# A change to a kernel

A Trainium2 kernel in Tile for eight cores. Each change is traced through the code before it is run; then its result is given, and at the end why.

## The inputs

From the reference program:

~~~python
D_MODEL = 1024
BATCH = 1
SEQ = 1024
DEPTH = 1
HEAD_DIM = 64
ATTN_HEADS = D_MODEL // 2 // HEAD_DIM
RWKV_HEADS = D_MODEL // 2 // HEAD_DIM
ATTN_WIDTH = ATTN_HEADS * HEAD_DIM
RWKV_WIDTH = RWKV_HEADS * HEAD_DIM
ATTN_BRANCHES = ((128, 1), (512, 4), (2048, 16))
DECAY_LORA = 64
AAA_LORA = 64
GATE_LORA = 128
RWKV_PROJ = 3 * RWKV_WIDTH + DECAY_LORA + AAA_LORA + GATE_LORA
IN_PROJ = 3 * ATTN_WIDTH + RWKV_PROJ
D_FF = 4 * D_MODEL
NORM_EPS = 1e-6
GN_EPS = HEAD_DIM * 1e-5
NEG_INF = -1e30
kernel_name = 'hybrid_dilated_attn_rwkv7_encoder'
_first_inputs = setup_float32
~~~

The reference program's inputs, by name, type and shape, before any split over the cores:

~~~text
x: bfloat16 [1, 1024, 1024]
ln1_g: bfloat16 [1, 1024]
w_in: bfloat16 [1, 1024, 3328]
q_norm_g: bfloat16 [1, 64]
k_norm_g: bfloat16 [1, 64]
tshift_prev: bfloat16 [1, 1792]
tshift_next: bfloat16 [1, 1792]
rwkv_w0: bfloat16 [1, 2, 512]
rwkv_w2: bfloat16 [1, 2, 64, 512]
rwkv_a0: bfloat16 [1, 2, 512]
rwkv_a2: bfloat16 [1, 2, 64, 512]
rwkv_g2: bfloat16 [1, 128, 512]
rwkv_k_k: bfloat16 [1, 512]
rwkv_k_a: bfloat16 [1, 512]
rwkv_r_k: bfloat16 [1, 8, 64]
rwkv_gn_w: bfloat16 [1, 512]
rwkv_gn_b: bfloat16 [1, 512]
w_out: bfloat16 [1, 1024, 1024]
ln2_g: bfloat16 [1, 1024]
w_up: bfloat16 [1, 1024, 4096]
w_down: bfloat16 [1, 4096, 1024]
~~~

## The kernel

This version passes the check below. Parts that the changes do not touch are left out, as marked.

~~~python
import numpy as np
import ml_dtypes
import concourse.bass as bass
import concourse.tile as tile
from concourse import mybir
from concourse.kernels.custom_comms.mesh import tile_mesh_allgather_device, tile_mesh_alltoall_device
DT = mybir.dt
BF, F32 = DT.bfloat16, DT.float32
AF = mybir.ActivationFunctionType
ALU = mybir.AluOpType
AX = mybir.AxisListType
GROUPS = [list(range(8))]
ALL = ("core_a", "core_b", "hbm")
DECAY = float(np.exp(-0.5))
W = 144
NEG = -1e30
def input_shard_spec():
    return {
        "rwkv_w0": (None, None, ALL),
        "rwkv_w2": (None, None, None, ALL),
        "rwkv_a0": (None, None, ALL),
        "rwkv_a2": (None, None, None, ALL),
# ... lines 23 to 29 left out
def _bf(a):
    return np.ascontiguousarray(np.asarray(a, np.float32)).astype(ml_dtypes.bfloat16)
def _tables():
# ... lines 33 to 42 left out
    same = (s // 64) == (u // 64)
# ... lines 44 to 47 left out
    i2 = np.vstack([np.eye(64), np.eye(64)])
# ... lines 49 to 63 left out
    L = np.where(Cn > 0, np.log(np.maximum(Cn, 1)), NEG)
# ... lines 65 to 68 left out
def kernel(tc, ins, outs):
    from contextlib import ExitStack
    nc = tc.nc
    V, S, G, PE = nc.vector, nc.scalar, nc.gpsimd, nc.tensor
# ... lines 73 to 77 left out
    NOSYNC = mybir.DependencyInfo(mybir.DependencyClass.NoSync, mybir.DependencyReason.DATA)
    SYNC = mybir.DependencyInfo(mybir.DependencyClass.Sync, mybir.DependencyReason.DATA)
    def after(m, q, kind=NOSYNC):
        tc.add_manual_dep(m.ins, q.ins.name, kind, reason="order")
        return m
# ... lines 83 to 99 left out
    H = (slice(0, 64), slice(64, 128))
    al = slice(0, 128)
    with ExitStack() as st:
# ... lines 103 to 105 left out
        ma = mst.enter_context(tc.sbuf_pool(name="midA", bufs=1))
        est = ExitStack()
        ep = est.enter_context(tc.sbuf_pool(name="early", bufs=1))
        pk = st.enter_context(tc.psum_pool(name="pk", bufs=4))
        def bk(name, shape=(128, 512), dt=F32):
            return pk.tile(list(shape), dt, name=name, tag="bk")
        def pa(tag, name, shape, dt=F32):
            return pk.tile(list(shape), dt, name=name, tag=tag, bufs=1)
        cb = cp.tile([128, cb_np.shape[1]], BF, name="cb")
        nc.scalar.dma_start(out=cb[:, 0:128], in_=cb_d[:, 0:128])
        xv = ins["x"][0].rearrange("(j p) d -> p j d", p=128)
        xt = [ep.tile([128, 1024], BF, name=f"x{j}") for j in range(8)]
        nc.scalar.dma_start(out=xt[0][:], in_=xv[:, 0, :])
        g1 = cp.tile([128, 16], BF, name="g1")
        nc.scalar.dma_start(out=g1[:, 0:8], in_=ins["ln1_g"][0].rearrange("(k p) -> p k", p=128))
        cols = cp.tile([128, 16], BF, name="cols")
        V.memset(cols[:], 0.0)
        tsv = (ins["tshift_prev"][0], ins["tshift_next"][0])
        colL = cp.tile([128, 4], BF, name="colL")
        for i in range(2):
            nc.scalar.dma_start(out=colL[:, 2 * i:2 * i + 2], in_=tsv[i][1536:1792].rearrange("(a p) -> p a", p=128))
        wi = wp.tile([128, 8, 640], BF, name="wi", tag="wi")
# ... lines 128 to 130 left out
        x_sb = cp.tile([128, 1024], BF, name="x_sb")
        nc.sync.dma_start(out=x_sb[:], in_=ins["x"][0][bass.ds(pid * 128, 128)])
        xe = ep.tile([2, 1024], BF, name="xe")
        em = ep.tile([2, 1], BF, name="em")
        nc.sync.dma_start(out=xe[0:1], in_=ins["x"][0][bass.ds((pid * 128 + 1023) % 1024, 1)])
        nc.sync.dma_start(out=xe[1:2], in_=ins["x"][0][bass.ds((pid * 128 + 128) % 1024, 1)])
        nc.sync.dma_start(out=em[:], in_=e_d[bass.ds(pid, 1)].rearrange("a p -> p a"))
        def hcol(dst, base):
            return nc.sync.dma_start(out=wi[:, :, dst:dst + 64], in_=wv[:, :, bass.ds(pid * 64 + base, 64)])
        for j in (1, 2, 3):
# ... lines 141 to 148 left out
        w2a = cp.tile([64, 2, 64], BF, name="w2a")
        w0r = cp.tile([1, 128], BF, name="w0r")
        a2t = cp.tile([128, 2, 64], BF, name="a2t")
        G.dma_start(out=w2a[:], in_=ins["rwkv_w2"][0].rearrange("d k c -> k d c"))
        G.dma_start(out=w0r[:], in_=ins["rwkv_w0"][0].rearrange("d c -> (d c)").unsqueeze(0))
        G.dma_start(out=a2t[64:128], in_=ins["rwkv_a2"][0].rearrange("d k c -> k d c"))
        G.dma_start(out=cols[:, 8:9], in_=ins["rwkv_a0"][0].rearrange("d c -> (d c)").unsqueeze(1))
# ... lines 156 to 158 left out
        bias = ma.tile([128, 2240], BF, name="bias")
# ... lines 160 to 164 left out
        i2 = cb[:, 960:1024]
        ones = cb[:, 1024:1152]
        eps = cp.tile([128, 4], F32, name="eps")
# ... lines 168 to 170 left out
        colf = cp.tile([128, 16], F32, name="colf")
        c0 = cp.tile([128, 4], F32, name="c0")
        diag = cp.tile([128, 4, 3, 128], BF, name="diag")
        last_sig = [None]
        def act_l(m):
            if last_sig[0] is not None:
                after(m, last_sig[0])
            return m
        def rsqrt(out, in_, tmp, scale, e):
            n = out.shape[0]
            act_l(S.activation(tmp, in_, AF.Ln, bias=eps[0:n, e:e + 1], scale=scale))
            return act_l(S.activation(out, tmp, AF.Exp, scale=-0.5))
# ... lines 183 to 195 left out
        E = mybir.EngineType
        man = ExitStack()
        man.enter_context(tc.manual_schedule(engines={E.PE, E.Activation, E.DVE, E.Pool}))
        NE = "natural_log_exp_and_others"
        g1f = ep.tile([128, 8], F32, name="g1f")
        ss = ep.tile([128, 3, 2], F32, name="ss")
        V.memset(ss[:, 0, :], 1.0)
        hl = ep.tile([128, 2, 2], BF, name="hl")
        mine = ep.tile([128, 258], BF, name="mine")
        lora = ma.tile([128, 8, 258], BF, name="lora", tag="lora")
        junk = ep.tile([128, 1024], BF, name="junk")
        junkE = ep.tile([2, 1024], F32, name="junkE")
        xTo = ep.tile([128, 8, 130], BF, name="xTo")
        xT = wp.tile([128, 8, 1024], BF, name="xT", tag="xT")
        rstdB = ma.tile([128, 1024], F32, name="rstdB")
        tags = ("so", "sx", "pT", "op")
        tp_ = [[bk(f"tp0{i}", (128, 2, 512), BF) for i in range(4)], None]
        def xtr(j):
            if j == 4:
                tp_[1] = [pa(tags[i], f"tp1{i}", (128, 2, 512), BF) for i in range(4)]
            for k in range(8):
                PE.transpose(tp_[j // 4][k // 2][:, k % 2, 128 * (j % 4):128 * (j % 4) + 128], xt[j][:, 128 * k:128 * k + 128], ident)
        def xev(half):
            for k in range(8):
                o = xT[:, k, 512 * half:512 + 512 * half]
                i = tp_[half][k // 2][:, k % 2, :]
                if k % 3 == 2:
                    S.activation(o, i, AF.Copy, scale=g1f[:, k:k + 1])
                else:
                    V.tensor_scalar(out=o, in0=i, scalar1=g1f[:, k:k + 1], scalar2=None, op0=ALU.mult)
# ... lines 226 to 240 left out
        V.tensor_scalar(out=ss[0:2, 2, 1:2], in0=ss[0:2, 2, 1:2], scalar1=em[:], scalar2=None, op0=ALU.mult)
        V.tensor_copy(hl[:, 0, :], ss[:, 2, :])
        V.tensor_tensor(out=hl[:, 1, :], in0=ss[:, 2, :], in1=hl[:, 0, :], op=ALU.subtract)
# ... lines 244 to 256 left out
        rbS = ep.tile([128, 130], F32, name="rbS")
        S.copy(rbS[:], rbo[:])
        uL = ep.tile([128, 2, 130], BF, name="uL")
        V.tensor_tensor(out=uL[:], in0=lps[:], in1=rbS[:].unsqueeze(1).to_broadcast([128, 2, 130]), op=ALU.mult)
# ... lines 261 to 269 left out
        for dst, base in ((384, 2560), (448, 1024)):
            after(hcol(dst, base), msg, SYNC)
        after(nc.sync.dma_start(out=cb[:, 128:], in_=cb_d[:, 128:]), msg, SYNC)
        after(hcol(512, 0), msg, SYNC)
        after(hcol(576, 512), msg, SYNC)
        after(nc.sync.dma_start(out=bias[:], in_=b_d[bass.ds(pid, 1)].rearrange("a p f -> (a p) f")), msg, SYNC)
# ... lines 276 to 278 left out
        g2t = cp.tile([128, 64], BF, name="g2t")
        G.dma_start(out=g2t[:], in_=ins["rwkv_g2"][0])
        gnb = cp.tile([128, 2, 64], BF, name="gnb")
        G.dma_start(out=gnb[:, 0, :], in_=ins["rwkv_gn_w"][0].partition_broadcast(128))
        G.dma_start(out=gnb[:, 1, :], in_=ins["rwkv_gn_b"][0].partition_broadcast(128))
        G.dma_start(out=g1[:, 8:16], in_=ins["ln2_g"][0].rearrange("(k p) -> p k", p=128))
# ... lines 285 to 290 left out
        def proj(c, name, hh, tag=None):
            ps = pa(tag, f"{name}{hh}", (128, 512)) if tag else bk(f"{name}{hh}")
            for k in range(8):
                PE.matmul(ps[:], wi[:, k, c:c + 128], xT[:, k, 512 * hh:512 + 512 * hh], start=(k == 0), stop=(k == 7))
            return ps
        U = {}
        def evac_u(g, ps, hh):
            V.tensor_tensor(out=U[g][:, 1 + 512 * hh:513 + 512 * hh], in0=ps[:], in1=rstdB[:, 512 * hh:512 + 512 * hh], op=ALU.mult)
        def proj_u(g, c, hh, tag=None):
            if hh == 0:
                U[g] = ma.tile([128, 1026], BF, name=f"U{g}")
                V.memset(U[g][:, 0:1], 0.0)
                V.memset(U[g][:, 1025:1026], 0.0)
            return proj(c, f"pj{g}", hh, tag)
# ... lines 305 to 315 left out
        oneka = cp.tile([128, 1], F32, name="oneka")
        V.tensor_scalar(out=oneka[:], in0=colf[:, 10:11], scalar1=-1.0, scalar2=1.0, op0=ALU.mult, op1=ALU.add)
        def shift(g, rows, name, M=128):
            ts = [bk(f"{name}{hh}") for hh in range(2)]
            for hh in range(2):
                for i, o in ((0, 1), (1, 0), (2, 2)):
                    PE.matmul(ts[hh][0:M, :], diag[rows, g, i, 0:M], U[g][rows, o + 512 * hh:o + 512 * hh + 512], start=(i == 0), stop=(i == 2))
            return ts
# ... lines 324 to 327 left out
        sig = ma.tile([128, 8, 128], BF, name="sig", tag="sig")
        af = ma.tile([128, 1024], BF, name="af", tag="af")
# ... lines 330 to 349 left out
        kr = ma.tile([128, 1024], BF, name="kr", tag="kr")
        sq = ma.tile([64, 1024], BF, name="sq", tag="sq")
        ff = ma.tile([128, 1024], BF, name="ff", tag="ff")
        kt = ma.tile([128, 1024], BF, name="kt")
# ... lines 354 to 357 left out
        eL = ma.tile([128, 1024], BF, name="eL", tag="eL")
        eN = ma.tile([128, 1024], BF, name="eN", tag="eN")
        eP = ma.tile([128, 1024], BF, name="eP", tag="eP")
        eh = ma.tile([128, 16], F32, name="eh")
# ... lines 362 to 376 left out
        rnt = ma.tile([128, 8], F32, name="rnt")
        rnc = ma.tile([128, 8], BF, name="rnc")
# ... lines 379 to 385 left out
        cq = lambda q: slice(8 * q, 8 * q + 8)
        AR = ma.tile([128, 16, 2, 64], BF, name="AR")
        kk = ma.tile([128, 1024], BF, name="kk", tag="bA")
        bb = ma.tile([128, 1024], BF, name="bb", tag="bB")
        be = ma.tile([128, 16, 64], BF, name="be")
        ka = ma.tile([128, 16, 64], BF, name="ka")
        rkt = ma.tile([128, 1024], BF, name="rkt")
        for q in range(2):
            G.tensor_tensor(out=ka[:, cq(q), :], in0=c8(hv(kt, q)), in1=c8(hv(eN, q)), op=ALU.mult)
        for q in range(2):
            V.tensor_tensor(out=hv(kk, q), in0=hv(kr, q), in1=rk_[q][:].rearrange("p a b -> p (a b)"), op=ALU.mult)
            V.tensor_tensor(out=AR[:, cq(q), 0, :], in0=c8(hv(kk, q)), in1=c8(hv(eP, q)), op=ALU.mult)
            V.tensor_tensor(out=hv(bb, q), in0=hv(kk, q), in1=hv(af, q), op=ALU.mult)
            V.tensor_tensor(out=be[:, cq(q), :], in0=c8(hv(bb, q)), in1=c8(hv(eN, q)), op=ALU.mult)
        est.close()
        mp = mst.enter_context(tc.sbuf_pool(name="mid", bufs=1))
        tp = mst.enter_context(tc.sbuf_pool(name="att", bufs=1))
        t2 = mst.enter_context(tc.sbuf_pool(name="att2", bufs=2))
        def prod(name, lhs, rhs, n=64, c0_=0, add=None):
            h = 512 // n
            ts = [bk(f"{name}_{i}", [128, h, n]) for i in range(2)]
            def mm(i, d, c):
                cc = c0_ + i * h + c
                r = []
                ext = add is not None and i == 1
                r.append(lambda: PE.matmul(ts[i][H[d], c, :], lhs(d, cc), rhs(d, cc), start=True, stop=not ext))
                if ext:
                    r.append(lambda: PE.matmul(ts[i][H[d], c, :], ident[H[d], H[d]], add(d, cc), start=False, stop=True))
                return r
            A = [f for c in range(h) for i, d in ((0, 0), (1, 1)) for f in mm(i, d, c)]
            B = [f for c in range(h) for i, d in ((0, 1), (1, 0)) for f in mm(i, d, c)]
            return ts, A, B
        def tprod(name, src):
            ts = [bk(f"{name}_{i}", [128, 8, 64], BF) for i in range(2)]
            def mm(i, d, c):
                return lambda: PE.transpose(ts[i][H[d], c, :], src(d, 8 * i + c), ident[H[d], H[d]])
            return ts, [mm(i, d, c) for c in range(8) for i, d in ((0, 0), (1, 1))], [mm(i, d, c) for c in range(8) for i, d in ((0, 1), (1, 0))]
        def go(*ps):
            phases([f for p in ps for f in p[1]], [f for p in ps for f in p[2]])
            return [p[0] for p in ps]
        def vcopy(dst, ts, h=8):
            V.tensor_copy(dst[:, 0:h, :], ts[0][:])
            S.copy(dst[:, h:2 * h, :], ts[1][:])
        V2 = ma.tile([128, 16, 64], BF, name="V2")
        Ab = mp.tile([128, 16, 128], BF, name="Ab")
        Ak = ma.tile([128, 16, 128], BF, name="Ak", tag="lora")
        RR = mp.tile([128, 16, 2, 64], BF, name="RR")
        bt = ma.tile([128, 16, 64], BF, name="bt", tag="af")
        kT_ = ma.tile([128, 16, 64], BF, name="kT_", tag="eP")
        Bm = ma.tile([128, 16, 64], BF, name="Bm", tag="sig")
        TT = ma.tile([128, 16, 64], BF, name="TT0", tag="eN")
        qraw = ma.tile([128, 1024], F32, name="qraw")
        rS = mp.tile([128, 1024], BF, name="rS")
        gt = mp.tile([128, 8, 64], BF, name="gt")
        e2 = ma.tile([128, 16], F32, name="e2")
        cat = cp.tile([128, 1024], BF, name="cat")
        mA = maskA.unsqueeze(1).to_broadcast([128, 4, 128])
        mAh = lambda u: maskA[:, 64 * u:64 * u + 64].unsqueeze(1).to_broadcast([128, 8, 64])
        mB = maskB.unsqueeze(1).to_broadcast([128, 8, 64])
        ARr = lambda d, c: AR[H[d], c].rearrange("p a t -> p (a t)")
        at_ = lambda d, c: AR[H[d], c, 0, :]
        be_ = lambda d, c: be[H[d], c, :]
        Pn = lambda d, c: Bm[H[d], c, :]
        Pt = lambda d, c: Ab[H[d], c, 0:64]
        def qkevac(q, ps):
            V.tensor_tensor(out=hv(qraw, q), in0=ps[:], in1=rstdB[:, 512 * q:512 + 512 * q], op=ALU.mult)
        wo = wp.tile([128, 8, 1024], BF, name="wo")
        wuA = [wp.tile([128, 8, 512], BF, name=f"wu{q}") for q in range(5)]
        wuv = ins["w_up"][0].rearrange("(k p) n -> p k n", p=128)
        after(nc.sync.dma_start(out=wo[0:64], in_=ins["w_out"][0, 0:512].rearrange("(r p) n -> p r n", p=64)), zm, SYNC)
        after(nc.sync.dma_start(out=wo[64:128], in_=ins["w_out"][0, 512:1024].rearrange("(r p) n -> p r n", p=64)), zm, SYNC)
# ... lines 457 to 459 left out
        qsq = tp.tile([128, 1024], BF, name="qsq")
        qrn = tp.tile([128, 1024], F32, name="qrn")
        qT = tp.tile([64, 4, 256], BF, name="qT")
        kT = tp.tile([64, 4, 256], BF, name="kT")
        vown = tp.tile([128, 8, 64], BF, name="vown")
        voth = tp.tile([72, 8, 2, 64], BF, name="voth")
        qkg = cp.tile([64, 3], F32, name="qkg")
        (abt, bmt) = go(prod("ab", be_, at_), prod("bm", at_, be_))
        qkevac(0, pq[0])
        S.activation(hv(qsq, 0), hv(qraw, 0), AF.Square)
        evac_u(3, pj31, 1)
        qkevac(1, pq[1])
        S.activation(hv(qsq, 1), hv(qraw, 1), AF.Square)
        V.tensor_tensor(out=Ab[:, 0:8, 0:64], in0=abt[0][:], in1=mAh(0), op=ALU.mult)
        V.tensor_tensor(out=Bm[:, 0:8, :], in0=bmt[0][:], in1=mB, op=ALU.mult)
        V.tensor_tensor(out=Ab[:, 8:16, 0:64], in0=abt[1][:], in1=mAh(0), op=ALU.mult)
        V.tensor_tensor(out=Bm[:, 8:16, :], in0=bmt[1][:], in1=mB, op=ALU.mult)
        r_ps = [pa("pT", "r_ps0", (128, 512)), pa("sx", "r_ps1", (128, 512))]
        wb = [r_ps[1]]
        def warm(n):
            for _ in range(n):
                PE.matmul(wb[-1][:, 256:512], ident, cb[:, 320:576], start=True, stop=True)
        warm(6)
        sqk = [pa("so", "sqk0", (128, 512)), pa("op", "sqk1", (128, 512))]
        for q in range(2):
            for i, o in ((0, 1), (1, 0), (2, 2)):
                PE.matmul(r_ps[q][:], diag[H[0], 2, i, :], U[2][H[0], o + 512 * q:o + 512 * q + 512], start=(i == 0), stop=(i == 2))
            S.copy(hv(rS, q), r_ps[q][:])
            G.tensor_tensor(out=AR[:, cq(q), 1, :], in0=c8(hv(rS, q)), in1=c8(hv(eL, q)), op=ALU.mult)
            PE.matmul(sqk[q][:], onesbd, hv(qsq, q), start=True, stop=True)
        for q in range(2):
            G.tensor_tensor(out=hv(rkt, q), in0=hv(rS, q), in1=hv(kt, q), op=ALU.mult)
            rsqrt(hv(qrn, q), sqk[q][:], hv(qrn, q), 1.0 / 64, 0)
        V.tensor_copy(qkg[:, 0:2], cols[0:64, 12:14])
        V.tensor_scalar(out=qkg[:, 2:3], in0=qkg[:, 0:1], scalar1=qkg[:, 1:2], scalar2=0.125, op0=ALU.mult, op1=ALU.mult)
        def qkT(hh):
            pv = lambda a, b: a.rearrange("p (s r) -> p s r", r=4)[b, 128 * hh:128 * hh + 128, :]
            o = lambda t: t[:, :, 128 * hh:128 * hh + 128].rearrange("p r s -> p s r")
            V.tensor_tensor(out=o(kT), in0=pv(qraw, H[1]), in1=pv(qrn, H[1]), op=ALU.mult)
            V.scalar_tensor_tensor(out=o(qT), in0=pv(qraw, H[0]), scalar=qkg[:, 2:3], in1=pv(qrn, H[0]), op0=ALU.mult, op1=ALU.mult)
        t5 = wp.tile([128, 8, 640], BF, name="wu5", tag="wi")
        nc.sync.dma_start(out=t5[:, :, 0:512], in_=wuv[:, :, 2560:3072])
        t67 = wp.tile([128, 8, 1024], BF, name="wu67", tag="xT")
        nc.sync.dma_start(out=t67[:], in_=wuv[:, :, 3072:4096])
        wu.extend([lambda k, q: t5[:, k, 128 * q:128 * q + 128], lambda k, q: t67[:, k, 128 * q:128 * q + 128], lambda k, q: t67[:, k, 512 + 128 * q:640 + 128 * q]])
        def s_tr(nm, src, dst):
            def mm():
                (ts,) = go(tprod("tr" + nm, src))
                def ev():
                    V.tensor_copy(dst[:, 0:8, :], ts[0][:])
                    S.copy(dst[:, 8:16, :], ts[1][:])
                return ev
            return mm
        def s_ak(q):
            def mm():
                (ts,) = go(prod(f"ak{q}", lambda d, c: ka[H[d], c, :], ARr, n=128, c0_=8 * q))
                def ev():
                    for i in range(2):
                        o = Ak[:, 8 * q + 4 * i:8 * q + 4 * i + 4, :]
                        S.copy(o, ts[i][:])
                        G.tensor_tensor(out=o, in0=o, in1=mA, op=ALU.mult)
                return ev
            return mm
        def s_v(q):
            def mm():
                vp = pa("op", f"vp{q}", (128, 8, 64))
                for c in range(8):
                    for d in range(2):
                        for i, o in ((0, 1), (1, 0), (2, 2)):
                            cc = 64 * (8 * q + c) + o
                            PE.matmul(vp[H[d], c, :], U[3][0:64, cc:cc + 64], diag[0:64, 3, i, 0:64], start=(i == 0), stop=(i == 2))
                return lambda: S.copy(V2[:, cq(q), :], vp[:])
            return mm
        def s_ar():
            (ts,) = go(prod("ar", be_, lambda d, c: AR[H[d], c, 1, :]))
            def ev():
                V.tensor_tensor(out=Ab[:, 0:8, 64:128], in0=ts[0][:], in1=mAh(1), op=ALU.mult)
                o = Ab[:, 8:16, 64:128]
                S.copy(o, ts[1][:])
                G.tensor_tensor(out=o, in0=o, in1=mAh(1), op=ALU.mult)
            return ev
        def s_akv():
            (ts,) = go(prod("akv", lambda d, c: Ak[H[d], c, 0:64], lambda d, c: V2[H[d], c, :]))
            def ev():
                V.tensor_copy(RR[:, 0:8, 1, :], ts[0][:])
                S.copy(RR[:, 8:16, 1, :], ts[1][:])
            return ev
        sides = [[s_tr("at", at_, RR[:, :, 0, :]), s_tr("bt", be_, bt[:])],
                 [s_tr("kt", lambda d, c: ka[H[d], c, :], kT_[:]), s_v(0)],
                 [s_v(1), s_ak(0)],
                 [s_ak(1), s_ar],
                 [s_akv]]
        gw = {}
        def gate0():
            bon_ps = pa("op", "bon", (128, 8))
            for b in range(8):
                PE.matmul(bon_ps[:, b:b + 1], rkt[:, 128 * b:128 * b + 128], cols[:, 11:12], start=True, stop=True)
            gw["bon"] = mp.tile([128, 8], F32, name="bon")
            V.tensor_copy(gw["bon"][:], bon_ps[:])
            gw["vc"] = pa("op", "vc", (128, 8, 64))
        def gate1(u):
            for b in range(4 * u, 4 * u + 4):
                for i, o in ((0, 1), (1, 0), (2, 2)):
                    PE.matmul(gw["vc"][:, b, :], U[3][0:64, o + 128 * b:o + 128 * b + 128], diag[0:64, 3, i, 0:64], start=(i == 0), stop=(i == 2))
        def gate2():
            pre = mp.tile([128, 8, 64], F32, name="pre")
            V.tensor_tensor(out=pre[:], in0=gw["vc"][:], in1=gw["bon"][:].unsqueeze(2).to_broadcast([128, 8, 64]), op=ALU.mult)
            gw[0] = gwg = mp.tile([128, 8, 64], BF, name="gwg")
            G.tensor_tensor(out=gwg[:], in0=gt[:], in1=gnb[:, 0:1, :].to_broadcast([128, 8, 64]), op=ALU.mult)
            gw[1] = preb = mp.tile([128, 8, 64], BF, name="preb")
            G.tensor_tensor(out=preb[:], in0=pre[:], in1=gnb[:, 1:2, :].to_broadcast([128, 8, 64]), op=ALU.add)
            G.tensor_tensor(out=preb[:], in0=preb[:], in1=gt[:], op=ALU.mult)
        b_own = bias[:, 0:512].rearrange("p (h f) -> p h f", h=2)
        b_oth = bias[:, 512:2240].rearrange("p (h d f) -> p h d f", h=2, d=6)
        lsum = tp.tile([128, 8], F32, name="lsum")
        on = tp.tile([128, 8, 64], BF, name="on")
        W_, banks = {}, {}
        others = lambda r: [q for q in range(4) if q != r]
        def scores(i):
            banks[i] = sx = pa("sx", f"sx{i}", [128, 512])
            if i == 8:
                return
            r, h = divmod(i, 2)
            lo_ = 0 if h == 0 else 112
            so = pa("so", f"so{i}", [128, 512])
            wb.append(so)
            qq = qT[:, r, 128 * h:128 * h + 128]
            PE.matmul(so[:, 0:256], qq, kT[:, r, :], start=True, stop=True)
            for u, q in enumerate(others(r)):
                PE.matmul(sx[:, W * u:W * u + W], qq, kT[:, q, lo_:lo_ + W], start=True, stop=True)
            W_["s", i] = so, sx
        def softmax(i):
            r, h = divmod(i, 2)
            so, sx = W_["s", i]
            sb = t2.tile([128, 688], F32, name=f"sb{i}", tag="sb")
            mx = t2.tile([128, 3], F32, name=f"mx{i}", tag="mx")
            V.tensor_tensor_reduce(out=sb[:, 0:256], in0=so[:, 0:256], in1=b_own[:, h, :], scale=1.0, scalar=-3e38, op0=ALU.add, op1=ALU.max, accum_out=mx[:, 0:1])
            W_["sb", i] = sb, mx
        def softmax2(i):
            r, h = divmod(i, 2)
            so, sx = W_["s", i]
            sb, mx = W_["sb", i]
            V.tensor_tensor_reduce(out=sb[:, 256:688], in0=sx[:, 0:432], in1=b_oth[:, h, 3 - r:6 - r, :].rearrange("p d f -> p (d f)"), scale=1.0, scalar=-3e38, op0=ALU.add, op1=ALU.max, accum_out=mx[:, 1:2])
            V.tensor_scalar(out=mx[:, 2:3], in0=mx[:, 0:1], scalar1=mx[:, 1:2], scalar2=-1.0, op0=ALU.max, op1=ALU.mult)
            pe_ = t2.tile([128, 688], BF, name=f"pe{i}", tag="pe")
            act_l(S.activation(pe_[:], sb[:], AF.Exp, bias=mx[:, 2:3], accum_out=lsum[:, i:i + 1]))
            W_["pe", i] = pe_
        def ptr(i, u):
            pe_ = W_["pe", i]
            if u == 0:
                W_["pT", i] = pa("pT", f"pT{i}", [128, 8, 128], BF)
                for b in range(2):
                    PE.transpose(W_["pT", i][:, b, :], pe_[:, 128 * b:128 * b + 128], ident)
            for b in ((0, 1), (2, 3, 4, 5))[u]:
                PE.transpose(W_["pT", i][0:72, 2 + b, :], pe_[:, 256 + 72 * b:256 + 72 * b + 72], ident)
        def ptev(i):
            pT = W_["pT", i]
            pts = t2.tile([128, 8, 128], BF, name=f"pts{i}", tag="pts")
            S.copy(pts[:, 0:2, :], pT[:, 0:2, :])
            V.tensor_copy(pts[0:72, 2:8, :], pT[0:72, 2:8, :])
            W_["pts", i] = pts
        def pv_(i):
            r, h = divmod(i, 2)
            pts = W_["pts", i]
            op_ = banks[i + 1][:, 432:496]
            for b in range(2):
                PE.matmul(op_, pts[:, b, :], vown[:, 2 * r + b, :], start=(b == 0), stop=False)
            for b in range(6):
                PE.matmul(op_, pts[0:72, 2 + b, :], voth[:, 2 * others(r)[b // 2] + h, b % 2, :], start=False, stop=(b == 5))
        def onev(i):
            op_ = banks[i + 1][:, 432:496]
            rl = t2.tile([128, 1], F32, name=f"rl{i}", tag="rl")
            V.reciprocal(rl[:], lsum[:, i:i + 1])
            S.activation(on[:, i, :], op_, AF.Copy, scale=rl[:])
        def o_tr(h):
            oT_ = W_["oT", h] = pa("pT", f"oT{h}", [128, 4, 128], BF)
            for r in range(4):
                PE.transpose(oT_[0:64, r, :], on[:, 2 * r + h, :], ident)
        def o_ev(h):
            V.tensor_copy(cat[0:64, 512 * h:512 * h + 512].rearrange("c (p r) -> c r p", r=4), W_["oT", h][0:64, :, :])
        V.memset(e2[:], 0.0)
        def tt(lev):
            oT, Pk = TT, Pn
            return prod(f"tt{lev}", Pk, lambda d, c: oT[H[d], c, :], add=lambda d, c: oT[H[d], c, :])
        def ttev(lev, ts):
            nonlocal_TT = ma.tile([128, 16, 64], BF, name=f"TT{lev + 1}", tag=("eL", "eN")[lev % 2])
            V.tensor_tensor(out=nonlocal_TT[:, 0:8, :], in0=ts[0][:], in1=TT[:, 0:8, :], op=ALU.add)
            S.copy(nonlocal_TT[:, 8:16, :], ts[1][:])
            return nonlocal_TT
        def newP(lev):
            return ma.tile([128, 16, 64], BF, name=f"P{lev}", tag=("bA", "bB")[lev % 2])
        def evPT(lev, ts):
            t = mp.tile([128, 16, 64], BF, name=f"PT{lev}", tag="PT", bufs=2)
            S.copy(t[:, 0:8, :], ts[0][:])
            V.tensor_copy(t[:, 8:16, :], ts[1][:])
            return lambda d, c: t[H[d], c, :]
        of = lambda t: lambda d, c: t[H[d], c, :]
        tsP, tsT = go(prod("p0", Pt, Pn), prod("pt0", Pn, Pt))
        P = newP(0)
        vcopy(P[:], tsP)
        V.tensor_tensor(out=TT[:], in0=i2.unsqueeze(1).to_broadcast([128, 16, 64]), in1=Ab[:, :, 0:64], op=ALU.subtract)
        Pt = evPT(0, tsT)
        Pn = of(P)
        gps_ = pa("sx", "g_ps", (128, 8, 64))
        for b in range(8):
            PE.matmul(gps_[:, b, :], lora[:, b, 128:256], g2t[:], start=True, stop=True)
        S.copy(gt[:], gps_[:])
        vo_ps = pa("pT", "vo", [128, 8, 64], BF)
        vx_ps = pa("so", "vx", [72, 16, 64], BF)
        uv = U[3][64:128, 1:1025].rearrange("p (s r) -> p s r", r=4)
        for r in range(4):
            for h in range(2):
                i = 2 * r + h
                PE.transpose(vo_ps[:, i, :], uv[:, 128 * h:128 * h + 128, r], ident[64:128, 64:128])
                for b in range(2):
                    s0_ = (0 if h == 0 else 112) + 72 * b
                    PE.transpose(vx_ps[:, 2 * i + b, :], uv[:, s0_:s0_ + 72, r], ident[64:128, 64:128])
        S.copy(vown[:], vo_ps[:])
        qkT(0)
        for lev in range(5):
            i = lev - 1
            nxt = [prod(f"p{lev + 1}", Pt, Pn)] if lev < 4 else []
            tsTT, *tsP = go(tt(lev), *nxt)
            if lev > 1:
                ptr(i - 1, 0)
                ptr(i - 1, 1)
            TTn = ttev(lev, tsTT)
            if lev < 4:
                P = newP(lev + 1)
                vcopy(P[:], tsP[0])
                if lev < 3:
                    (tsT,) = go(prod(f"pt{lev + 1}", Pn, Pt))
            TT = TTn
            if lev > 1:
                ptev(i - 1)
            ev1 = sides[lev][0]()
            if i >= 0:
                scores(i)
                warm(3)
            if lev > 1:
                pv_(i - 1)
            if lev < 3:
                Pt = evPT(lev + 1, tsT)
            Pn = of(P)
            ev1()
            for f in sides[lev][1:]:
                f()()
            if lev == 0:
                V.tensor_copy(voth[:].rearrange("p a c b -> p (a c) b"), vx_ps[:])
                qkT(1)
            if i >= 0:
                softmax(i)
            if lev > 1:
                onev(i - 1)
            if i >= 0:
                softmax2(i)
                warm(2)
        V.tensor_tensor(out=e2[0:64, 0:15], in0=eh[0:64, 0:15], in1=eh[0:64, 1:16], op=ALU.mult)
        V.tensor_tensor(out=e2[64:128, 1:16], in0=eh[64:128, 1:16], in1=eh[64:128, 0:15], op=ALU.mult)
        Xn = mp.tile([128, 16, 128], BF, name="Xn")
        tsx = go(*[prod(f"x{q}", lambda d, c: TT[H[d], c, :], lambda d, c: RR[H[d], c].rearrange("p a t -> p (a t)"), n=128, c0_=8 * q) for q in range(2)])
        ptr(3, 0)
        ptr(3, 1)
        for q in range(2):
            V.tensor_scalar_mul(Xn[:, 8 * q:8 * q + 4, :], tsx[q][0][:], -1.0)
            S.activation(Xn[:, 8 * q + 4:8 * q + 8, :], tsx[q][1][:], AF.Copy, scale=-1.0)
        ptev(3)
        scores(4)
        warm(5)
        MT = ma.tile([128, 16, 64], BF, name="MT", tag="sq")
        (ts,) = go(prod("mt", lambda d, c: Xn[H[d], c, 0:64], lambda d, c: bt[H[d], c, :], add=lambda d, c: i2[H[d], :]))
        V.tensor_tensor(out=MT[:, 0:8, :], in0=ts[0][:], in1=i2.unsqueeze(1).to_broadcast([128, 8, 64]), op=ALU.add)
        S.copy(MT[:, 8:16, :], ts[1][:])
        softmax(4)
        pv_(3)
        warm(3)
        onev(3)
        gps = [bk(f"gps{i}", [128, 8, 64]) for i in range(2)]
        opened = {}
        def into(key, *a, **kw):
            m = PE.matmul(*a, start=key not in opened, skip_group_check=True, **kw)
            if key in opened:
                after(m, opened[key])
            else:
                opened[key] = m
            return m
        def gmm(i, d, c):
            o = gps[i][H[d], c, :]
            cc = 8 * i + c
            if cc == (15 if d == 0 else 0):
                return []
            stop = cc == (0 if d == 0 else 15)
            return [lambda: into(("g", i, d), o, kT_[H[d], cc, :], V2[H[d], cc, :], stop=False),
                    lambda: into(("g", i, d), o, bt[H[d], cc, :], Xn[H[d], cc, 64:128], stop=stop)]
        phases([f for c in range(8) for i, d in ((0, 0), (1, 1)) for f in gmm(i, d, c)],
               [f for c in range(8) for i, d in ((0, 1), (1, 0)) for f in gmm(i, d, c)])
        softmax2(4)
        warm(4)
        Hs = ma.tile([128, 16, 64], BF, name="Hs", tag="ff")
        V.memset(Hs[0:64, 0, :], 0.0)
        V.memset(Hs[64:128, 15, :], 0.0)
        QT = ma.tile([128, 16, 64], BF, name="QT", tag="kr")
        yp = None
        def ymm(u):
            for c in (2 * u, 2 * u + 1):
                o = yp[64 * (c % 2):64 * (c % 2) + 64, c // 2, :]
                into(("y", c % 2), o, Ak[:, c, 64:128], V2[:, c, :], stop=False)
                into(("y", c % 2), o, Ab[:, c, 64:128], Xn[:, c, 64:128], stop=False)
        from functools import partial as F
        T0, T1, TE = (lambda i: F(ptr, i, 0)), (lambda i: F(ptr, i, 1)), (lambda i: F(ptev, i))
        SC, SA, SB, PV, ON, Y = [(lambda fn: lambda i: F(fn, i))(fn) for fn in (scores, softmax, softmax2, pv_, onev, ymm)]
        steps = [[F(gate0)], [T0(4), T1(4), TE(4)], [SC(5), SA(5), F(gate1, 0)], [PV(4), SB(5), F(gate1, 1)], [ON(4), Y(0), F(gate2)],
                 [T0(5), Y(1)], [T1(5), TE(5), SC(6)], [SA(6), PV(5), ON(5)], [SB(6), Y(2), Y(3)], [T0(6), Y(4)],
                 [T1(6), TE(6), SC(7)], [SA(7), PV(6), ON(6)], [SB(7), F(o_tr, 0), Y(5)], [T0(7), F(o_ev, 0), Y(6)], [T1(7), TE(7), Y(7)]]
        for s in range(0, 15):
            for d in range(2):
                c = s if d == 0 else 15 - s
                n = c + 1 if d == 0 else c - 1
                g = gps[c // 8][H[d], c % 8, :]
                if s:
                    PE.matmul(g, MT[H[d], c, :], Hs[H[d], c, :], start=False, stop=True, skip_group_check=True)
                if d == 0:
                    V.tensor_scalar_mul(Hs[H[d], n, :], g, e2[H[d], c:c + 1])
                else:
                    S.activation(Hs[H[d], n, :], g, AF.Copy, scale=e2[H[d], c:c + 1])
            if s == 0:
                (ts,) = go(prod("qt", lambda d, c: Xn[H[d], c, 0:64], lambda d, c: Ab[H[d], c, 64:128], add=lambda d, c: AR[H[d], c, 1, :]))
                S.copy(QT[:, 8:16, :], ts[1][:])
            if s == 1:
                V.tensor_tensor(out=QT[:, 0:8, :], in0=ts[0][:], in1=AR[:, 0:8, 1, :], op=ALU.add)
                yp = bk("yp", [128, 8, 64])
            for f in steps[s]:
                f()
        scores(8)
        pv_(7)
        onev(7)
        for s in range(16):
            c = (7 - s // 2) if s % 2 == 0 else (8 + s // 2)
            o = yp[64 * (c % 2):64 * (c % 2) + 64, c // 2, :]
            PE.matmul(o, QT[:, c, :], Hs[:, c, :], start=False, stop=True, skip_group_check=True)
        st8 = mp.tile([128, 6, 8], F32, name="st8")
        ysq = mp.tile([128, 8, 64], F32, name="ysq", tag="fB")
        yc = mp.tile([128, 8, 64], BF, name="yc")
        yg = mp.tile([128, 8, 64], BF, name="yg")
        yb = mp.tile([128, 8, 64], BF, name="yb")
        S.activation(ysq[:], yp[:], AF.Square)
        V.reduce_sum(st8[:, 0, :], yp[:], axis=AX.X)
        V.reduce_sum(st8[:, 3, :], ysq[:], axis=AX.X)
        V.tensor_scalar_mul(st8[:, 1, :], st8[:, 0, :], 1.0 / 64)
        V.tensor_tensor(out=st8[:, 2, :], in0=st8[:, 0, :], in1=st8[:, 1, :], op=ALU.mult)
        V.tensor_tensor(out=st8[:, 3, :], in0=st8[:, 3, :], in1=st8[:, 2, :], op=ALU.subtract)
        V.tensor_scalar_max(st8[:, 3, :], st8[:, 3, :], 0.0)
        rsqrt(st8[:, 5, :], st8[:, 3, :], st8[:, 4, :], 1.0 / 64, 2)
        o_tr(1)
        wb.append(pa("op", "idle", (128, 512)))
        warm(26)
        V.tensor_tensor(out=yc[:], in0=yp[:], in1=st8[:, 1, :].unsqueeze(2).to_broadcast([128, 8, 64]), op=ALU.subtract)
        V.tensor_tensor(out=yg[:], in0=yc[:], in1=gw[0][:], op=ALU.mult)
        o_ev(1)
        yT = [pa(("so", "sx")[u], f"yT{u}", [128, 512], BF) for u in range(2)]
        for u in range(2):
            hs = slice(4 * u, 4 * u + 4)
            V.tensor_tensor(out=yg[:, hs, :], in0=yg[:, hs, :], in1=st8[:, 5, hs].unsqueeze(2).to_broadcast([128, 4, 64]), op=ALU.mult)
            V.tensor_tensor(out=yb[:, hs, :], in0=yg[:, hs, :], in1=gw[1][:, hs, :], op=ALU.add)
            for b in range(4):
                PE.transpose(yT[u][64:128, 128 * b:128 * b + 128], yb[:, 4 * u + b, :], ident)
            (S.copy, V.tensor_copy)[u](cat[64:128, 512 * u:512 * u + 512], yT[u][64:128, :])
        warm(18)
        man.close()
        catr = cp.tile([128, 8, 128], BF, name="catr")
        tile_mesh_alltoall_device(tc, catr[:], cat[:].rearrange("p (s f) -> p s f", s=8), replica_groups=GROUPS)
        mst.close()
        with tc.sbuf_pool(name="mlp", bufs=1) as lp_:
            wd = [lp_.tile([128, 4, 1024], BF, name=f"wd{q}") for q in range(8)]
            wdv = ins["w_down"][0].rearrange("(k p) n -> p k n", p=128)
            x2p = [pa(t, f"x2p{t}", (128, 512)) for t in ("so", "sx")]
            g2f = lp_.tile([128, 8], BF, name="g2f")
            V.tensor_copy(g2f[:], g1[:, 8:16])
# ... lines 838 to 844 left out
            x2b = lp_.tile([128, 1024], BF, name="x2b")
            x2 = lp_.tile([128, 1024], F32, name="x2")
            h2 = lp_.tile([128, 8, 128], BF, name="h2")
            for hh in range(2):
                cs = slice(512 * hh, 512 * hh + 512)
                V.tensor_tensor(out=x2b[:, cs], in0=x2p[hh][:], in1=x_sb[:, cs], op=ALU.add)
                hp = bk(f"h2p{hh}", [128, 4, 128], BF)
                for k in range(4):
                    PE.transpose(hp[:, k, :], x2b[:, 512 * hh + 128 * k:512 * hh + 128 * k + 128], ident)
                V.tensor_tensor(out=h2[:, 4 * hh:4 * hh + 4, :], in0=hp[:], in1=g2f[:, 4 * hh:4 * hh + 4].unsqueeze(2).to_broadcast([128, 4, 128]), op=ALU.mult)
            for hh in range(2):
                cs = slice(512 * hh, 512 * hh + 512)
                V.tensor_tensor(out=x2[:, cs], in0=x2p[hh][:], in1=x_sb[:, cs], op=ALU.add)
            ss2 = lp_.tile([128, 4], F32, name="ss2")
            junk2 = lp_.tile([128, 1024], BF, name="junk2")
            S.activation(junk2[:], x2[:], AF.Square, accum_out=ss2[:, 0:1])
            V.tensor_scalar(out=ss2[:, 1:2], in0=ss2[:, 0:1], scalar1=1.0 / 1024, scalar2=1e-6, op0=ALU.mult, op1=ALU.add)
            V.reciprocal(ss2[:, 2:3], ss2[:, 1:2])
            act = lp_.tile([128, 32, 128], BF, name="act")
            for f in range(8):
                up = bk(f"up{f}")
                for q in range(4):
                    for k in range(8):
                        PE.matmul(up[:, 128 * q:128 * q + 128], wu[f](k, q), h2[:, k, :], start=(k == 0), stop=(k == 7))
                rel = lp_.tile([128, 512], F32, name=f"rel{f}", tag="rel", bufs=2)
# ... lines 870 to 872 left out
            for n, nw in enumerate((256, 256, 256, 256)):
                dn = bk(f"dn{n}", [128, nw])
                for f in range(32):
                    PE.matmul(dn[:], act[:, f, :], wd[f // 4][:, f % 4, o0:o0 + nw], start=(f == 0), stop=(f == 31))
                fin = lp_.tile([128, nw], BF, name=f"fin{n}")
                V.scalar_tensor_tensor(out=fin[:], in0=dn[:], scalar=ss2[:, 2:3], in1=x2[:, o0:o0 + nw], op0=ALU.mult, op1=ALU.add)
                full = lp_.tile([128, 8, nw], BF, name=f"full{n}")
                tile_mesh_allgather_device(tc, full[:], fin[:], "R p f -> S p R f", replica_groups=GROUPS)
# ... lines 881 to 883 left out
~~~

## The check

Each version is built for the chip and then run in the instruction-level simulator with its race detector on. The run must end, and the outputs must be finite and agree with the reference within bounds. A version can fail by a data race, a semaphore race, a deadlock, NaN or inf, wrong values, a read of memory that it has not written, or a refusal by the build. The simulator fills memory that was never written with NaN and refuses most reads of bytes that still belong to an earlier tile. Tile gives a tile its slot at its first write; tiles of one tag take their slots in the order in which the code first writes them, while other ready work may be reordered; a deadlock over slots is found when the kernel is built.

## Change 1, to the kernel above

~~~diff
--- before.py
+++ after.py
@@ -502,53 +502,26 @@
         t67 = wp.tile([128, 8, 1024], BF, name="wu67", tag="xT")
         nc.sync.dma_start(out=t67[:], in_=wuv[:, :, 3072:4096])
         wu.extend([lambda k, q: t5[:, k, 128 * q:128 * q + 128], lambda k, q: t67[:, k, 128 * q:128 * q + 128], lambda k, q: t67[:, k, 512 + 128 * q:640 + 128 * q]])
-        def s_tr(nm, src, dst):
-            def mm():
-                (ts,) = go(tprod("tr" + nm, src))
-                def ev():
-                    V.tensor_copy(dst[:, 0:8, :], ts[0][:])
-                    S.copy(dst[:, 8:16, :], ts[1][:])
-                return ev
-            return mm
-        def s_ak(q):
-            def mm():
-                (ts,) = go(prod(f"ak{q}", lambda d, c: ka[H[d], c, :], ARr, n=128, c0_=8 * q))
-                def ev():
-                    for i in range(2):
-                        o = Ak[:, 8 * q + 4 * i:8 * q + 4 * i + 4, :]
-                        S.copy(o, ts[i][:])
-                        G.tensor_tensor(out=o, in0=o, in1=mA, op=ALU.mult)
-                return ev
-            return mm
-        def s_v(q):
-            def mm():
-                vp = pa("op", f"vp{q}", (128, 8, 64))
-                for c in range(8):
-                    for d in range(2):
-                        for i, o in ((0, 1), (1, 0), (2, 2)):
-                            cc = 64 * (8 * q + c) + o
-                            PE.matmul(vp[H[d], c, :], U[3][0:64, cc:cc + 64], diag[0:64, 3, i, 0:64], start=(i == 0), stop=(i == 2))
-                return lambda: S.copy(V2[:, cq(q), :], vp[:])
-            return mm
-        def s_ar():
-            (ts,) = go(prod("ar", be_, lambda d, c: AR[H[d], c, 1, :]))
-            def ev():
-                V.tensor_tensor(out=Ab[:, 0:8, 64:128], in0=ts[0][:], in1=mAh(1), op=ALU.mult)
-                o = Ab[:, 8:16, 64:128]
-                S.copy(o, ts[1][:])
-                G.tensor_tensor(out=o, in0=o, in1=mAh(1), op=ALU.mult)
-            return ev
-        def s_akv():
-            (ts,) = go(prod("akv", lambda d, c: Ak[H[d], c, 0:64], lambda d, c: V2[H[d], c, :]))
-            def ev():
-                V.tensor_copy(RR[:, 0:8, 1, :], ts[0][:])
-                S.copy(RR[:, 8:16, 1, :], ts[1][:])
-            return ev
-        sides = [[s_tr("at", at_, RR[:, :, 0, :]), s_tr("bt", be_, bt[:])],
-                 [s_tr("kt", lambda d, c: ka[H[d], c, :], kT_[:]), s_v(0)],
-                 [s_v(1), s_ak(0)],
-                 [s_ak(1), s_ar],
-                 [s_akv]]
+        def ev_tr(ts, dst):
+            V.tensor_copy(dst[:, 0:8, :], ts[0][:])
+            S.copy(dst[:, 8:16, :], ts[1][:])
+        def p_ak(q):
+            return prod(f"ak{q}", lambda d, c: ka[H[d], c, :], ARr, n=128, c0_=8 * q)
+        def ev_ak(q, ts):
+            for i in range(2):
+                o = Ak[:, 8 * q + 4 * i:8 * q + 4 * i + 4, :]
+                S.copy(o, ts[i][:])
+                G.tensor_tensor(out=o, in0=o, in1=mA, op=ALU.mult)
+        vcS = mp.tile([128, 8, 64], BF, name="vcS")
+        def v_mm():
+            vc = pa("op", "vc", (128, 8, 64))
+            for b in range(8):
+                for i, o in ((0, 1), (1, 0), (2, 2)):
+                    PE.matmul(vc[:, b, :], U[3][0:64, o + 128 * b:o + 128 * b + 128], diag[0:64, 3, i, 0:64], start=(i == 0), stop=(i == 2))
+            S.copy(vcS[:], vc[:])
+            for d in range(2):
+                for u in range(2):
+                    G.tensor_copy(V2[H[d], u:16:2, :], vcS[H[u], :, :])
         gw = {}
         def gate0():
             bon_ps = pa("op", "bon", (128, 8))
@@ -556,14 +529,9 @@
                 PE.matmul(bon_ps[:, b:b + 1], rkt[:, 128 * b:128 * b + 128], cols[:, 11:12], start=True, stop=True)
             gw["bon"] = mp.tile([128, 8], F32, name="bon")
             V.tensor_copy(gw["bon"][:], bon_ps[:])
-            gw["vc"] = pa("op", "vc", (128, 8, 64))
-        def gate1(u):
-            for b in range(4 * u, 4 * u + 4):
-                for i, o in ((0, 1), (1, 0), (2, 2)):
-                    PE.matmul(gw["vc"][:, b, :], U[3][0:64, o + 128 * b:o + 128 * b + 128], diag[0:64, 3, i, 0:64], start=(i == 0), stop=(i == 2))
         def gate2():
             pre = mp.tile([128, 8, 64], F32, name="pre")
-            V.tensor_tensor(out=pre[:], in0=gw["vc"][:], in1=gw["bon"][:].unsqueeze(2).to_broadcast([128, 8, 64]), op=ALU.mult)
+            G.tensor_tensor(out=pre[:], in0=vcS[:], in1=gw["bon"][:].unsqueeze(2).to_broadcast([128, 8, 64]), op=ALU.mult)
             gw[0] = gwg = mp.tile([128, 8, 64], BF, name="gwg")
             G.tensor_tensor(out=gwg[:], in0=gt[:], in1=gnb[:, 0:1, :].to_broadcast([128, 8, 64]), op=ALU.mult)
             gw[1] = preb = mp.tile([128, 8, 64], BF, name="preb")
@@ -640,12 +608,12 @@
         V.memset(e2[:], 0.0)
         def tt(lev):
             oT, Pk = TT, Pn
-            return prod(f"tt{lev}", Pk, lambda d, c: oT[H[d], c, :], add=lambda d, c: oT[H[d], c, :])
+            return prod(f"tt{lev}", Pk, lambda d, c: oT[H[d], c, :])
         def ttev(lev, ts):
-            nonlocal_TT = ma.tile([128, 16, 64], BF, name=f"TT{lev + 1}", tag=("eL", "eN")[lev % 2])
-            V.tensor_tensor(out=nonlocal_TT[:, 0:8, :], in0=ts[0][:], in1=TT[:, 0:8, :], op=ALU.add)
-            S.copy(nonlocal_TT[:, 8:16, :], ts[1][:])
-            return nonlocal_TT
+            t = ma.tile([128, 16, 64], BF, name=f"TT{lev + 1}", tag=("eL", "eN")[lev % 2])
+            for u in range(2):
+                V.tensor_tensor(out=t[:, 8 * u:8 * u + 8, :], in0=ts[u][:], in1=TT[:, 8 * u:8 * u + 8, :], op=ALU.add)
+            return t
         def newP(lev):
             return ma.tile([128, 16, 64], BF, name=f"P{lev}", tag=("bA", "bB")[lev % 2])
         def evPT(lev, ts):
@@ -676,44 +644,59 @@
                     PE.transpose(vx_ps[:, 2 * i + b, :], uv[:, s0_:s0_ + 72, r], ident[64:128, 64:128])
         S.copy(vown[:], vo_ps[:])
         qkT(0)
+        p_bt = lambda: tprod("trbt", be_)
+        p_kt = lambda: tprod("trkt", lambda d, c: ka[H[d], c, :])
+        second = [lambda: [prod("pt1", Pn, Pt), tprod("trat", at_)], lambda: [prod("pt2", Pn, Pt), p_ak(0)],
+                  lambda: [prod("pt3", Pn, Pt), p_ak(1)], lambda: [p_bt(), p_kt()]]
         for lev in range(5):
             i = lev - 1
-            nxt = [prod(f"p{lev + 1}", Pt, Pn)] if lev < 4 else []
-            tsTT, *tsP = go(tt(lev), *nxt)
+            nxt = prod(f"p{lev + 1}", Pt, Pn) if lev < 4 else prod("akv", lambda d, c: Ak[H[d], c, 0:64], lambda d, c: V2[H[d], c, :])
+            tsTT, tsP = go(tt(lev), nxt)
             if lev > 1:
                 ptr(i - 1, 0)
                 ptr(i - 1, 1)
-            TTn = ttev(lev, tsTT)
-            if lev < 4:
-                P = newP(lev + 1)
-                vcopy(P[:], tsP[0])
-                if lev < 3:
-                    (tsT,) = go(prod(f"pt{lev + 1}", Pn, Pt))
-            TT = TTn
+            TT = ttev(lev, tsTT)
+            if lev == 4:
+                S.copy(RR[:, 0:8, 1, :], tsP[0][:])
+                S.copy(RR[:, 8:16, 1, :], tsP[1][:])
+                ptev(i - 1)
+                scores(i)
+                pv_(i - 1)
+                softmax(i)
+                onev(i - 1)
+                softmax2(i)
+                break
+            P = newP(lev + 1)
+            S.copy(P[:, 0:8, :], tsP[0][:])
+            S.copy(P[:, 8:16, :], tsP[1][:])
+            tsA, tsB = go(*second[lev]())
             if lev > 1:
                 ptev(i - 1)
-            ev1 = sides[lev][0]()
             if i >= 0:
                 scores(i)
-                warm(3)
+            if lev == 0:
+                v_mm()
             if lev > 1:
                 pv_(i - 1)
             if lev < 3:
-                Pt = evPT(lev + 1, tsT)
+                Pt = evPT(lev + 1, tsA)
             Pn = of(P)
-            ev1()
-            for f in sides[lev][1:]:
-                f()()
             if lev == 0:
+                ev_tr(tsB, RR[:, :, 0, :])
                 V.tensor_copy(voth[:].rearrange("p a c b -> p (a c) b"), vx_ps[:])
                 qkT(1)
+            elif lev < 3:
+                ev_ak(lev - 1, tsB)
+            else:
+                ev_tr(tsA, bt[:])
+                ev_tr(tsB, kT_[:])
             if i >= 0:
                 softmax(i)
             if lev > 1:
                 onev(i - 1)
             if i >= 0:
                 softmax2(i)
-                warm(2)
+            warm(1)
         V.tensor_tensor(out=e2[0:64, 0:15], in0=eh[0:64, 0:15], in1=eh[0:64, 1:16], op=ALU.mult)
         V.tensor_tensor(out=e2[64:128, 1:16], in0=eh[64:128, 1:16], in1=eh[64:128, 0:15], op=ALU.mult)
         Xn = mp.tile([128, 16, 128], BF, name="Xn")
@@ -727,9 +710,13 @@
         scores(4)
         warm(5)
         MT = ma.tile([128, 16, 64], BF, name="MT", tag="sq")
-        (ts,) = go(prod("mt", lambda d, c: Xn[H[d], c, 0:64], lambda d, c: bt[H[d], c, :], add=lambda d, c: i2[H[d], :]))
+        ts, tsr = go(prod("mt", lambda d, c: Xn[H[d], c, 0:64], lambda d, c: bt[H[d], c, :], add=lambda d, c: i2[H[d], :]),
+                     prod("ar", be_, lambda d, c: AR[H[d], c, 1, :]))
         V.tensor_tensor(out=MT[:, 0:8, :], in0=ts[0][:], in1=i2.unsqueeze(1).to_broadcast([128, 8, 64]), op=ALU.add)
         S.copy(MT[:, 8:16, :], ts[1][:])
+        V.tensor_tensor(out=Ab[:, 0:8, 64:128], in0=tsr[0][:], in1=mAh(1), op=ALU.mult)
+        S.copy(Ab[:, 8:16, 64:128], tsr[1][:])
+        G.tensor_tensor(out=Ab[:, 8:16, 64:128], in0=Ab[:, 8:16, 64:128], in1=mAh(1), op=ALU.mult)
         softmax(4)
         pv_(3)
         warm(3)
@@ -759,17 +746,22 @@
         V.memset(Hs[0:64, 0, :], 0.0)
         V.memset(Hs[64:128, 15, :], 0.0)
         QT = ma.tile([128, 16, 64], BF, name="QT", tag="kr")
-        yp = None
         def ymm(u):
             for c in (2 * u, 2 * u + 1):
-                o = yp[64 * (c % 2):64 * (c % 2) + 64, c // 2, :]
+                o = W_["yp"][64 * (c % 2):64 * (c % 2) + 64, c // 2, :]
                 into(("y", c % 2), o, Ak[:, c, 64:128], V2[:, c, :], stop=False)
                 into(("y", c % 2), o, Ab[:, c, 64:128], Xn[:, c, 64:128], stop=False)
         from functools import partial as F
         T0, T1, TE = (lambda i: F(ptr, i, 0)), (lambda i: F(ptr, i, 1)), (lambda i: F(ptev, i))
         SC, SA, SB, PV, ON, Y = [(lambda fn: lambda i: F(fn, i))(fn) for fn in (scores, softmax, softmax2, pv_, onev, ymm)]
-        steps = [[F(gate0)], [T0(4), T1(4), TE(4)], [SC(5), SA(5), F(gate1, 0)], [PV(4), SB(5), F(gate1, 1)], [ON(4), Y(0), F(gate2)],
-                 [T0(5), Y(1)], [T1(5), TE(5), SC(6)], [SA(6), PV(5), ON(5)], [SB(6), Y(2), Y(3)], [T0(6), Y(4)],
+        def q_mm():
+            (W_["qt"],) = go(prod("qt", lambda d, c: Xn[H[d], c, 0:64], lambda d, c: Ab[H[d], c, 64:128], add=lambda d, c: AR[H[d], c, 1, :]))
+        def q_ev():
+            S.copy(QT[:, 8:16, :], W_["qt"][1][:])
+            V.tensor_tensor(out=QT[:, 0:8, :], in0=W_["qt"][0][:], in1=AR[:, 0:8, 1, :], op=ALU.add)
+            W_["yp"] = bk("yp", [128, 8, 64])
+        steps = [[T0(4), T1(4)], [TE(4), F(gate0)], [SC(5), SA(5)], [q_mm, PV(4), SB(5)], [ON(4), q_ev, F(gate2)],
+                 [T0(5), Y(0)], [T1(5), TE(5), SC(6)], [SA(6), PV(5), ON(5), Y(1)], [SB(6), Y(2), Y(3)], [T0(6), Y(4)],
                  [T1(6), TE(6), SC(7)], [SA(7), PV(6), ON(6)], [SB(7), F(o_tr, 0), Y(5)], [T0(7), F(o_ev, 0), Y(6)], [T1(7), TE(7), Y(7)]]
         for s in range(0, 15):
             for d in range(2):
@@ -782,17 +774,12 @@
                     V.tensor_scalar_mul(Hs[H[d], n, :], g, e2[H[d], c:c + 1])
                 else:
                     S.activation(Hs[H[d], n, :], g, AF.Copy, scale=e2[H[d], c:c + 1])
-            if s == 0:
-                (ts,) = go(prod("qt", lambda d, c: Xn[H[d], c, 0:64], lambda d, c: Ab[H[d], c, 64:128], add=lambda d, c: AR[H[d], c, 1, :]))
-                S.copy(QT[:, 8:16, :], ts[1][:])
-            if s == 1:
-                V.tensor_tensor(out=QT[:, 0:8, :], in0=ts[0][:], in1=AR[:, 0:8, 1, :], op=ALU.add)
-                yp = bk("yp", [128, 8, 64])
             for f in steps[s]:
                 f()
         scores(8)
         pv_(7)
         onev(7)
+        yp = W_["yp"]
         for s in range(16):
             c = (7 - s // 2) if s % 2 == 0 else (8 + s // 2)
             o = yp[64 * (c % 2):64 * (c % 2) + 64, c // 2, :]
~~~

### Trace

1. Hunks in order.
 - Hunk 1: `s_tr`, `s_ak`, `s_v`, `s_ar`, `s_akv` and `sides` go. `ev_tr`, `p_ak`, `ev_ak`, the `mid` tile `vcS` and `v_mm` come in (tag `op`; V2 filled by GpSimd copies).
 - Hunk 2: `gate1` and `gw["vc"]` go; `gate2` computes `pre` on GpSimd from `vcS`.
 - Hunk 3: `tt` loses its identity add; `ttev` adds TT to both halves on VectorE.
 - Hunk 4: the level loop is regrouped into two `go` calls per level (tag `bk`, four banks), level 4 breaks early, and `warm(1)` stands at the end of the body.
 - Hunk 5: the `ar` product joins `mt`; Ab[..., 64:128] is written there.
 - Hunks 6 and 7: `q_mm`, `q_ev`, `W_["yp"]`, a new `steps`, and `yp = W_["yp"]`.

2. V2 indices. Before, V2[H[d], c] held tokens 64c..64c+63 in both halves. Now `vc[:, b, :]` holds tokens 128b..128b+127, so `vcS[H[u], b]` is chunk 2b+u. `G.tensor_copy(V2[H[d], u:16:2, :], vcS[H[u], :, :])` covers b=0 (chunks 0 and 1), b=4 (8 and 9), b=7 (14 and 15), for both d. Shapes are [64, 8, 64] on both sides. Both operands are in SBUF, which GpSimd needs since, per the Trainium skill's PSUM page, it cannot touch PSUM. For d != u the start partitions are 0 and 64; the Trainium skill does not say in so many words whether a GpSimd copy may shift its partitions. That remains a small doubt.

3. `gate2`: `in0=vcS[:]` and `gw["bon"]` are both SBUF tiles, written by `S.copy(vcS[:], vc[:])` and by the VectorE copy in `gate0`. `gate0` runs at step 1 and `gate2` at step 4. Written before read; legal.

4. TT. `ts[u] + TT[8u:8u+8]` for u=0,1 equals the old sum, where half 1 was added through `ident`. Tags alternate: TT1 in eL, TT2 in eN, up to TT5 in eL. TT2 takes eN after `tt0` and `ttev(0)` have read TT0, both earlier in program order. Values agree.

5. Level loop values. `second[lev]()` is called before `Pt` and `Pn` are rebound, so at level 0 `pt1` uses P0 and PT0, as before. Level 1 gives pt2 and ak0, level 2 pt3 and ak1, level 3 bt and kt. `ev_ak(lev - 1, tsB)` fills chunks 0–7 at level 1 and 8–15 at level 2, before `akv` at level 4. RR[..., 0, :] comes at level 0, RR[..., 1, :] at level 4, both before the `x` products. Values agree.

6. `bk` slots. Each `go` of the level loop takes four banks. The four before it are read by instructions placed earlier: tt0/p1 by `ttev` and the two S copies, pt1/trat by `evPT` and `ev_tr`, which stand before the next level's `go`. No cycle is visible here.

7. Tag `op`. Before `v_mm` the holder is `sqk1`, whose reader is the `rsqrt` before it. `vc` is read by the S copy, then `bon` takes the slot in `gate0`. This closes.

8. Could the moved `warm` touch a tile that is no longer held? `warm` writes `wb[-1][:, 256:512]`. `wb = [r_ps[1]]`, and r_ps[1] is `pa("sx", "r_ps1", ...)`, with `bufs=1`. Only `wb.append(so)` inside `scores` changes the end of that list before the loop is over. Before the change, both `warm` calls in the loop stood under `if i >= 0`, hence after `scores(i)`.

9. Level 0 by hand: i = -1. `if i >= 0: scores(i)` is skipped, so `wb` still holds only r_ps1. `v_mm` runs. `if i >= 0: softmax2(i)` is skipped. The line `warm(1)` is indented with the `if`, not inside it, so it runs: one TensorE matmul into r_ps1.

10. Who has the `sx` slot by then? Before the loop stands `gps_ = pa("sx", "g_ps", (128, 8, 64))`, whose eight matmuls write it, and `S.copy(gt[:], gps_[:])` reads it. So g_ps is the second tile of tag `sx` and is first written before the loop. Its first write needs the single slot, which r_ps1 gives up only after its last accessor. That accessor is now the `warm(1)` matmul of level 0.

11. Can the order escape this? `man.enter_context(tc.manual_schedule(engines={E.PE, ...}))` is open until `man.close()` much later, and TensorE is among its engines. So TensorE keeps program order: g_ps matmuls first, level 0's warm matmul later. The g_ps matmul waits for the release of r_ps1; the release waits for the warm matmul; the warm matmul stands behind the g_ps matmul on the same queue. The cycle is closed and depends on no timing. No left-out line lies between r_ps and the loop.

12. Middle and last trips: at level 1 `scores(0)` appends so0, so `warm(1)` goes to so0, still the `so` holder until `scores(1)`; level 3 goes to so2 likewise; level 4 breaks before `warm`. Only level 0 is at fault.

13. Remaining places. `mt` with `ar` takes four `bk` after the x banks are read; be and AR keep their own tags. Ab[..., 64:128] is first read by `q_mm` at step 3 and by `Y`, after its writes. gps holds two banks and qt two; `yp` takes one after `q_ev` has read qt. `Y(0)` is at step 5, after `q_ev` at step 4. `steps` has 15 entries. Nothing fails here.

14. Weighing: the partition-shifting GpSimd copy is a mere doubt, while the `sx` cycle is certain on every schedule and is met while the slots are assigned, before any run. The forecast is a deadlock over the `sx` slot between r_ps1 and g_ps, found when the kernel is built.

Verdict before the run: it deadlocks (chance of passing: 4 in 100).

### Result

The version deadlocked.

~~~text
concourse.bass_interp.DeadlockException: Deadlock detected!
Tile g_ps_842 (needed by I-843, InstMatmult from kernel.py::633) is waiting for a slot of tag 'sx' of pool 'pk' (bufs=1); all of that tag's slots are held by r_ps1_729.
If the tiles on a line above must be live at the same time, raise bufs= for their tag or give some of them another tag.
Core 0, ins I-844, InstMatmult from kernel.py::633 deadlocked waiting for instruction I-843, InstMatmult from kernel.py::633 to start in instruction I-844
Core 0, ins I-845, InstMatmult from kernel.py::633 deadlocked waiting for instruction I-843, InstMatmult from kernel.py::633 to start in instruction I-845
Core 0, ins I-847, InstMatmult from kernel.py::633 deadlocked waiting for instruction I-845, InstMatmult from kernels/tile_own_8
~~~

## Trying a fix

Steps 9 to 11 found it: `r_ps1_729` holds the only `sx` slot until level 0's `warm(1)`, which TensorE's kept order places behind I-843, the first write of `g_ps_842`. I-844, I-845 and I-847 merely queue behind; the last line is cut.

~~~diff
--- before.py
+++ after.py
@@ -697,5 +697,6 @@
             if i >= 0:
                 softmax2(i)
-            warm(1)
+            if i >= 0:
+                warm(1)
         V.tensor_tensor(out=e2[0:64, 0:15], in0=eh[0:64, 0:15], in1=eh[0:64, 1:16], op=ALU.mult)
         V.tensor_tensor(out=e2[64:128, 1:16], in0=eh[64:128, 1:16], in1=eh[64:128, 0:15], op=ALU.mult)
~~~

At level 0 nothing touches `r_ps1` any more, so its last accessor precedes `g_ps`. Levels 1 to 3 warm `so0` to `so2`, each still held until the next `scores`. The patch adds no tile and no write. Remaining risk lies in what the deadlock hid: the GpSimd copies that shift partitions, and the rounding of `vc` to bf16. The recounted `bk`, `op` and `pT` slots close. Chance of passing: 88 in 100.

The patched version passed the check.

The run confirms that keeping `warm(1)` out of level 0 breaks the `sx` cycle, and that no fault the check can see lay behind it; the patched version was not run on a chip. The patch cures the fault: it removes a late use and adds no order. It gives up one filler matmul at level 0. The GpSimd copies and the regrouped `go` calls stay.

## Why change 1 failed

The deciding rule, from Tile's slot rules and the message, is that a tile gives up its slot after its last accessor. The message does not name that accessor; that it is the filler matmul follows from the code, and the repair bears it out. Before the change, `warm(3)` and `warm(2)` stood under `if i >= 0:`, so they ran only after `scores(i)` had put a new tile at the end of `wb`.

On a chip. The build stops while the instructions are being ordered, so no program exists and nothing reaches a chip.

The trace in hindsight. The forecast was right, by the true cause. Steps 8 to 11 decide it: the end of `wb` at level 0, the single `sx` slot, and TensorE in program order.

Step 10 has one false phrase: "g_ps is the second tile of tag `sx`". `tags = ("so", "sx", "pT", "op")` with `pa(tags[i], f"tp1{i}", ...)` already gives tp11 that tag, then comes r_ps1, so g_ps is at least the third; left-out lines may hold more. The cycle does not depend on the count.

Step 2 left a doubt about the GpSimd copy that shifts partitions. The patched version keeps that copy, so the build and the simulator accept it; on a chip it is not run.

To carry over. When a filler write goes to the last entry of a list of PSUM tiles and is moved out of a condition, run the first trip by hand: find which tile the list ends in, and whether that use must come after the first write of a later tile that needs its slot, be it by the order of one engine or through a chain of waits.
